# A change to a kernel

A Trainium2 kernel in raw Bass. Each change is traced through the code before it is run; then its result is given, and at the end why.

## The inputs

From the reference program:

~~~python
D_MODEL = 1024
BATCH = 1
SEQ = 512
DEPTH = 1
DEC_BATCH = 8
DEC_SEQ = 8
PAST_LEN = 4096
PAGE_SIZE = 128
HG_HEADS = 8
HG_DK = D_MODEL // HG_HEADS
HG_DV = HG_DK
HG_WIDTH = HG_HEADS * HG_DK
HG_CHUNK = 32
NSA_HEADS = 16
NSA_HD = D_MODEL // NSA_HEADS
NSA_KV_HEADS = 4
NSA_GROUP = NSA_HEADS // NSA_KV_HEADS
NSA_WIDTH = NSA_HEADS * NSA_HD
KV_WIDTH = NSA_KV_HEADS * NSA_HD
N_NSA_BRANCH = 3
CMP_BLOCK = 32
SEL_BLOCK = 64
SEL_TOPK = 8
WINDOW = 512
Q_BLOCK = 128
SEL_Q_BLOCK = 64
FORCE_BONUS = 1.0e4
ATT_SCALE = NSA_HD ** -0.5
N_BRANCH = 2
D_FF = 2816
CONV_W = 3
EPS = 1e-6
NEG = -1e30
IN_SPLITS = (HG_WIDTH,) * 4 + (NSA_WIDTH,) + (KV_WIDTH,) * 6 + (NSA_HEADS * N_NSA_BRANCH, N_BRANCH * D_MODEL)
IN_COLS = sum(IN_SPLITS)
IN_OFFSETS = [int(o) for o in np.cumsum(IN_SPLITS)[:-1]]
kernel_name = 'hybrid_hgrn2_nsa_convffn_step'
_drawn_inputs = setup_inputs
def setup_inputs(seed: int = 0) -> dict:
    key = jax.random.key(seed)
    ks = jax.random.split(key, 24)
    f32 = jnp.float32
    n_pages = PAST_LEN // PAGE_SIZE
    n_used = DEC_BATCH * n_pages
    n_pool = (5 * n_used + 3) // 4
    wb = min(WINDOW, PAST_LEN)
    nrm = lambda k, shape, s: jax.random.normal(k, shape, f32) * s
    page_table = jax.random.permutation(ks[0], n_pool)[:n_used].reshape(DEC_BATCH, n_pages).astype(jnp.int32)
    return {
        'x_prompt': nrm(ks[1], (BATCH, SEQ, D_MODEL), 1.0),
        'x_sample': nrm(ks[2], (DEC_BATCH, DEC_SEQ, D_MODEL), 1.0),
        'cache_cmp_kv': nrm(ks[3], (DEPTH, n_pool, PAGE_SIZE, 2, NSA_KV_HEADS, NSA_HD), 1.0),
        'cache_sel_kv': nrm(ks[4], (DEPTH, n_pool, PAGE_SIZE, 2, NSA_KV_HEADS, NSA_HD), 1.0),
        'page_table': page_table,
        'state_win_kv': nrm(ks[5], (DEPTH, DEC_BATCH, wb, 2, NSA_KV_HEADS, NSA_HD), 1.0),
        'state_hgrn': nrm(ks[6], (DEPTH, DEC_BATCH, HG_HEADS, HG_DK, HG_DV), 0.5),
        'state_conv': nrm(ks[7], (DEPTH, DEC_BATCH, CONV_W - 1, 2 * D_FF), 1.0),
        'w_in': nrm(ks[8], (DEPTH, D_MODEL, IN_COLS), D_MODEL ** -0.5),
        'hg_lb_logits': nrm(ks[9], (DEPTH + 1, HG_WIDTH), 0.1),
        'hg_norm_g': 1.0 + nrm(ks[10], (DEPTH, HG_DV), 0.05),
        'w_out': nrm(ks[11], (DEPTH, D_MODEL, D_MODEL), D_MODEL ** -0.5),
        'w_up': nrm(ks[12], (DEPTH, D_MODEL, 2 * D_FF), D_MODEL ** -0.5),
        'conv_w': nrm(ks[13], (DEPTH, CONV_W, 2 * D_FF), 0.5),
        'conv_b': nrm(ks[14], (DEPTH, 2 * D_FF), 0.01),
        'w_down': nrm(ks[15], (DEPTH, D_FF, D_MODEL), D_FF ** -0.5),
        'g_pre_mix': 1.0 + nrm(ks[16], (DEPTH, D_MODEL), 0.05),
        'g_post_mix': 1.0 + nrm(ks[17], (DEPTH, D_MODEL), 0.05),
        'g_pre_ffn': 1.0 + nrm(ks[18], (DEPTH, D_MODEL), 0.05),
        'g_post_ffn': 1.0 + nrm(ks[19], (DEPTH, D_MODEL), 0.05),
    }
def setup_inputs(seed=0):
    import zlib
    import numpy as np
    out = dict(_drawn_inputs(seed))
    spreads = {}
    factors = {'conv_b': 6.082}
    for name, (base, spread) in spreads.items():
        noise = np.random.default_rng([zlib.crc32(name.encode()), seed]).standard_normal(out[name].shape)
        drawn = base * np.exp(spread * noise) if base else spread * noise
        out[name] = __import__('jax').numpy.asarray(drawn.astype(out[name].dtype))
    for name, factor in factors.items():
        out[name] = (out[name] * factor).astype(out[name].dtype)
    return out
~~~

## The kernel

This version passes the check below. Parts that the changes do not touch are left out, as marked.

~~~python
import numpy as np
import concourse.bass as bass
from concourse import mybir
from contextlib import ExitStack
F32 = mybir.dt.float32
BF16 = mybir.dt.bfloat16
U32 = mybir.dt.uint32
I32 = mybir.dt.int32
ALU = mybir.AluOpType
ACT = mybir.ActivationFunctionType
AX = mybir.AxisListType
P = 128
D = 1024
T = 512
SB = 8
ST = 8
S = SB * ST
N = T + S
NHF = N // 2
KD = D // P
PT = T // P
TT = PT + 1
# ... lines 23 to 27 left out
NH, G, R, HD = 16, 4, 4, 64
KV = G * HD
BR = 3
CB = 32
PB = T // CB
NPG = 32
SELB = 64
NSB = NPG * P // SELB
# ... lines 36 to 40 left out
BONUS = 1.0e4
SCALE = HD ** -0.5
WB = 256
# ... lines 44 to 47 left out
NSLOT = 4
# ... lines 49 to 51 left out
U_NQ = U_CM + 1
U_NG = U_NQ + 8
# ... lines 54 to 57 left out
B_NG = B_NQ + 4
B_MG = B_NG + 1
B_WO = B_MG + 8
B_UP = B_WO + 4
B_DN = B_UP + NF
DN_T = [(0, 4), (4, 4), (8, 4), (12, 4), (16, 4), (20, 2)]
# ... lines 64 to 70 stand in the diff
        eng.wait_ge(semaphore, value)
def build(nc, x_p, x_s, cache_c, cache_s, ptab, win_kv, st_hg, st_cv, w_in, lb_lg, hg_g, w_out, w_up,
# ... lines 73 to 75 left out
    with ctx:
        def sb(name, shape, dt=F32):
            return ctx.enter_context(nc.sbuf_tensor(name, shape, dt))
        def sem(name):
            return ctx.enter_context(nc.semaphore(name))
        ident = sb("ident", [P, P])
        identb = sb("identb", [P, P], BF16)
        ones = sb("ones", [P, P])
        zerob = sb("zerob", [P, P], BF16)
# ... lines 85 to 96 left out
        rmat = sb("rmat", [P, G * ST])
        rmatT = sb("rmatT", [G * ST, P])
# ... lines 99 to 104 left out
        par = sb("par", [P, 33])
        cpar = sb("cpar", [P, 4, 2 * NF])
# ... lines 107 to 113 stand in the diff
        q8f = sb("q8f", [P, 1])
        pidx = sb("pidx", [P, SB, 8], U32)
# ... lines 116 to 120 left out
        ssm = sb("ssm", [P, 4])
        cfa = sb("cfa", [P, 4])
# ... lines 123 to 129 stand in the diff
            a = at[0] if start is None else start
            at[0] = a + n
            assert at[0] <= M, (at[0], M)
            return mem[:, a:a + n]
        hT = view(KD * N).rearrange("p (k n) -> p k n", n=N)
        a_ohg = at[0]
        ohg = view(KD * N).rearrange("p (k n) -> p k n", n=N)
        wring = view(NSLOT * KD * WB)
        wslot = [wring[:, s * KD * WB:(s + 1) * KD * WB] for s in range(NSLOT)]
        cmt = view(SB * 2 * KV).rearrange("p (b c) -> p b c", c=2 * KV)
# ... lines 140 to 156 left out
        s0s = [view(SB * P).rearrange("p (b v) -> p b v", v=P) for _ in range(2)]
        s1s = view(SB * P).rearrange("p (b v) -> p b v", v=P)
        at[0] = a_r
        xt = [view(D) for _ in range(2)]
# ... lines 161 to 166 stand in the diff
        kcz = view(4 * PB).rearrange("p (g e c) -> p g e c", g=2, e=2)
        qbd = view(SB * 2 * S).rearrange("p (b g q) -> p b g q", b=SB, g=2)
        a_vcz = at[0]
        vcz = view(G * R * HD).rearrange("p (g r d) -> p g r d", g=G, r=R)
# ... lines 171 to 173 left out
        pT = [view(T).rearrange("p (j t) -> p j t", t=P) for _ in range(4)]
        pcw = view(NH * PB).rearrange("p (h c) -> p h c", c=PB)
        pcm = view(NH * CB).rearrange("p (h c) -> p h c", c=CB)
        pcT = [view(T).rearrange("p (g t) -> p g t", t=P) for _ in range(2)]
        at[0] = a_d
# ... lines 179 to 190 stand in the diff
        kcs = view(2 * P).rearrange("p (g n) -> p g n", g=2)
        pTs.append(view(PGC * P).rearrange("p (j q) -> p j q", q=P))
        assert at[0] <= a_kvt + PT * 6 * KV
        at[0] = a_vcz
        psm, psg, pscT = view(P), view(P), [view(P) for _ in range(2)]
        pair, imp, imr, pen32 = view(NSB), view(NSB + 1), view(NSB + 1), view(NSB + 1)
        penq = [view(NSB + 1) for _ in range(2)]
# ... lines 198 to 224 left out
        ps = ctx.enter_context(nc.psum_tensor("ps", [P, 8, 512], F32))
        par_in = sem("par_in")
        pt_in = sem("pt_in")
# ... lines 228 to 238 left out
        proj = sem("proj")
# ... lines 240 to 245 left out
        idx_ok = sem("idx_ok")
# ... lines 247 to 274 left out
        qbd_ok = sem("qbd_ok")
# ... lines 276 to 290 left out
        t_ok = sem("t_ok")
        pT_ok = sem("pT_ok")
# ... lines 293 to 298 stand in the diff
        es_ok = sem("es_ok")
        esc_ok = sem("esc_ok")
# ... lines 301 to 304 left out
        et_ok = sem("et_ok")
        epT_ok = sem("epT_ok")
        epv_ok = sem("epv_ok")
        eo_ok = sem("eo_ok")
        c1_ok = sem("c1_ok")
        c2_ok = sem("c2_ok")
        c3_ok = sem("c3_ok")
        c4_ok = sem("c4_ok")
        c5_ok = sem("c5_ok")
        c6_ok = sem("c6_ok")
        c7_ok = sem("c7_ok")
        c8_ok = sem("c8_ok")
        c9_ok = sem("c9_ok")
        c10_ok = sem("c10_ok")
        pq_ok = sem("pq_ok")
# ... lines 320 to 337 left out
        y_ok = sem("y_ok")
        y_out = sem("y_out")
# ... lines 340 to 346 stand in the diff
        w_up3 = w_up.rearrange("l (k p) c -> p (l k) c", p=P)
        w_dn3 = w_down.rearrange("l (k p) c -> p (l k) c", p=P)
# ... lines 349 to 393 left out
        def block_used(b):
# ... lines 395 to 402 left out
            if b < B_WO:
                return proj, U_MG + 2 * (b - B_MG) + 2
            if b < B_UP:
                return wo_ok, TT
            if b < B_DN:
# ... lines 408 to 430 stand in the diff
            return gp, e, gp * 4 + r
        @block.sync
        def _(sp):
            for k, a in enumerate((g_pm, g_pf)):
                sp.dma_start(prow[8 * k:8 * k + 8, :], a.rearrange("l (k p) -> (l k) p", p=P)).then_inc(par_in, 16)
            sp.dma_start(prow[16:32, :], lb_lg.rearrange("l (k p) -> (l k) p", p=P)).then_inc(par_in, 16)
# ... lines 437 to 443 stand in the diff
            def weights(b):
                if b >= NSLOT:
                    sp.wait_ge(*block_used(b - NSLOT))
                for dst, src in wcols(b):
                    sp.dma_start(dst, src).then_inc(w_in_s[b % NSLOT], 16)
            for b in range(B_MG):
                weights(b)
            sp.wait_ge(gate_ok, 1)
            sp.dma_start(gate_d, gate[0:S, PT, :]).then_inc(gate_out, 16)
            sp.wait_ge(gate_out, 16)
# ... lines 454 to 493 stand in the diff
                sp.dma_start(xr[i % 2][0:TR[i], :], xrows(i)).then_inc(xr_in[i % 2], 16)
            for b in range(B_UP, B_ALL):
                weights(b)
# ... lines 497 to 508 left out
        def _(pool):
            g = nc.gpsimd
            done = [0]
            def c(ins):
                ins.then_inc(const, 1)
                done[0] += 1
            for v, x in ((ident, 0.0), (ones, 1.0), (penf, 0.0), (hmask, 1.0), (hmask_s, 1.0), (scanm, 1.0),
# ... lines 516 to 521 stand in the diff
                                  channel_multiplier=mult))
            sel(ident[:, :], [[-1, P]], 0, 1, 1.0, ALU.not_equal)
# ... lines 524 to 539 left out
            pool.wait_ge(idx_ok, 1)
            gathers = [0]
            def gather(n):
                for _ in range(n):
# ... lines 544 to 546 left out
                    wait(pool, cg_used, k - 2)
                    b, q = divmod(k, 8)
                    pool.indirect_dma_start(cring[k % 3], None, cache_rows,
                                            bass.IndirectOffsetOnAxis(pidx[:, b, q:q + 1], 0)).then_inc(cg_in[k % 3], 16)
                    gathers[0] += 1
            gather(3)
            for h in range(HH + 1):
                if h < HH:
                    wait(pool, ohg_ok, h - 1)
                    pool.dma_start(s0s[h % 2], st_hg[0, :, h, :, :].rearrange("b k v -> k b v")).then_inc(s0_in[h % 2], 16)
                if h > 0:
# ... lines 558 to 560 left out
                    for i in range(PT):
                        wait(pool, u_ok, 6 * (o - 1) + i + 3 if i < 2 else 6 * o + i - 1)
                        g.tensor_tensor(vm[i % 2], vo[:, i, :].unsqueeze(1).to_broadcast([P, CPT, P]),
                                        cmask[:, :].unsqueeze(2).to_broadcast([P, CPT, P]), ALU.mult).then_inc(vm_ok, 1)
                    wait(pool, u_ok, 6 * o)
                    g.tensor_tensor(vms[0:S], vo[0:S, PT, :].unsqueeze(1).to_broadcast([S, SB, P]),
                                    cmask_s[:, :].unsqueeze(2).to_broadcast([S, SB, P]), ALU.mult).then_inc(vm_ok, 1)
# ... lines 568 to 573 left out
                    gather(8 - 4 * (h > 0))
# ... lines 575 to 591 stand in the diff
                for a in range(2):
# ... lines 593 to 598 left out
        def _(act):
            a = nc.scalar
            n_a = [0]
            def link(ins):
                ins.then_inc(a_dn, 1)
                n_a[0] += 1
                act.wait_ge(a_dn, n_a[0])
            a.preload_act_table_set("natural_log_exp_and_others")
            for q in range(4):
                act.dma_start(pti[q:P:4, :], ptab.rearrange("b j -> j b"), allow_slow_non_contiguous=True).then_inc(pt_in, 16)
            act.wait_ge(dconst, 1)
            a.activation(lbt[:, 1:3, :], lbt[:, 1:3, :], ACT.Exp).then_inc(actc, 1)
            def factor(rows, ss, rs):
                link(a.activation(rs, ss, ACT.Ln, scale=1.0 / D, bias=epsc[0:rows]))
                a.activation(rs, rs, ACT.Exp, scale=-0.5).then_inc(rs_ok, 1)
            act.wait_ge(const, NCST + 2)
# ... lines 615 to 619 left out
            def unit(u):
                act.wait_ge(proj, u + 1)
# ... lines 622 to 714 left out
            for u in range(U_NQ, U_NG):
                unit(u)
                a.activation(halves(nqT[:, u - U_NQ, :]), pu(u), ACT.Copy, scale=SCALE).then_inc(nq_ok, 1)
# ... lines 718 to 721 left out
            def c_exp(i):
                act.wait_ge(cms_ok, i + 1)
                a.activation(pcw, pcw, ACT.Exp).then_inc(cex_ok, 1)
            def c_evac(i):
                act.wait_ge(cpt_ok, i + 1)
                if i >= 2:
                    act.wait_ge(pv_ok, (i - 1) * NU // PT)
                a.activation(pcT[i % 2], ps[:, 7, :].rearrange("p (g t) -> p g t", t=P), ACT.Copy).then_inc(cpT_ok, 1)
            c_exp(0)
            for n in range(NU + TLAG):
                if n < NU:
# ... lines 733 to 735 left out
                    wait(act, t_ok, n - 3)
                    a.activation(pr[n % 4][:, 0:w], ps[:, n % 3, 0:w], ACT.Exp, bias=nmx[:, n % 4:n % 4 + 1],
                                 accum_out=ssm[:, n % 4:n % 4 + 1]).then_inc(p_ok, 1)
                m = n - TLAG
                if m >= 0:
# ... lines 741 to 744 left out
                    wait(act, pv_ok, m - 3)
                    a.activation(pT[m % 4][:, 0:i + 1, :], ps[:, 3 + m % 2, 0:(i + 1) * P].rearrange("p (j t) -> p j t", t=P),
                                 ACT.Copy).then_inc(pT_ok, 1)
                if n % (NU // PT) == NU // PT - 4 and n < NU - 4:
# ... lines 749 to 763 stand in the diff
                        act.wait_ge(enm_ok, b + 1)
                    for q, (o, n) in enumerate(PIECES[k]):
                        v = sc[b % 2][:, o:o + n]
                        ins = a.activation(v, v, ACT.Exp, bias=est[:, b % 2, 12 + (q > 0):13 + (q > 0)],
                                           accum_out=est[:, b % 2, 14 + k + (q > 0):15 + k + (q > 0)])
                if 4 in ks:
                    ins.then_inc(eex_ok, 1)
            act.wait_ge(pv_ok, NU)
            act.wait_ge(kvo_out, 16 * (5 + SB))
            act.wait_ge(qbd_ok, 1)
# ... lines 774 to 776 left out
            for s in range(NC * SB + LAG):
                b, c = divmod(s, NC)
                if b < SB and c <= NPC:
                    kq = b * (NPC + 1) + c
                    act.wait_ge(ek_ok, kq + 1)
                    if kq >= 2:
                        bb, cc = divmod(kq - 2, NPC + 1)
                        act.wait_ge(es_ok, NC * bb + cc + 1)
                    a.activation(kTs[kq % 2], ps[:, 0:2, :], ACT.Copy).then_inc(ekT_ok, 1)
                m = s - LAG
                if m >= 0:
                    bb, cc = divmod(m, NC)
                    act.wait_ge(et_ok, m + 1)
                    wait(act, epv_ok, m - 1)
                    src = ps[:, 4 + m % 2, :].rearrange("p (j q) -> p j q", q=P)
# ... lines 792 to 796 left out
                if b + 1 < SB:
                    if c == 3:
                        e_c2(b + 1)
                    if c == 5:
# ... lines 801 to 810 stand in the diff
                a.activation(halves(mgb[u % 2]), pu(u), ACT.Exp, scale=-1.0)\
                    .then_inc(mge_ok, 1)
            for i in range(TT):
# ... lines 814 to 816 left out
                link(a.activation(junk2[0:n].rearrange("p (a c) -> p a c", a=2), ps[0:n, 2 * w:2 * w + 2, :], ACT.Square,
                                  accum_out=st_ss[0:n, 1, i:i + 1]))
# ... lines 819 to 826 left out
            def f_out(j):
                act.wait_ge(cot_ok, j + 1)
                a.activation(cvo.rearrange("p (a c) -> p a c", a=2)[:, :, j * P:(j + 1) * P],
                             ps[0:NCO, 6 + j % 2, 0:2 * P].rearrange("p (a c) -> p a c", a=2), ACT.Copy).then_inc(cvo_ok, 1)
            for j in range(NF):
                act.wait_ge(cin_ok, j + 1)
                wait(act, g_ok, j - 1)
                wait(act, cog_ok, j - 1)
# ... lines 835 to 863 left out
        def _(dve):
# ... lines 865 to 869 left out
            def link(ins):
                mark(ins)
                dve.wait_ge(v_dn, n_v[0])
# ... lines 873 to 890 left out
            for r in range(R):
                v.tensor_copy(rmatT[:, :].rearrange("p (g r t) -> p g r t", g=G, r=R)[:, :, r, :], iv)
            link(v.tensor_copy(rep8[:, :].rearrange("p (h t) -> p h t", t=ST), ident[0:ST, 0:ST].unsqueeze(1).to_broadcast([ST, NH, ST])))
            dve.wait_ge(pt_in, 80)
            v.tensor_scalar(q8i[:, :], q8i[:, :], 24, None, ALU.bitwise_and)
# ... lines 896 to 901 stand in the diff
            dve.wait_ge(actc, 1)
            link(v.tensor_tensor(lbt[:, 0, :], lbt[:, 1, :], lbt[:, 2, :], ALU.add))
# ... lines 904 to 911 left out
            def norm_tile(i):
                n = TR[i]
                dve.wait_ge(rs_ok, i + 1)
                wait(dve, xtr_ok, i - 1)
                v.tensor_scalar(xn[i % 2][0:n, :], xt[i % 2][0:n, :], st_rs[0:n, 0, i:i + 1], None, ALU.mult).then_inc(xn_ok, 1)
            def tile_out(i, pairn, gcol, count):
                n = TR[i]
                dve.wait_ge(xtr_ok, count)
                src = ps[:, 2 * pairn:2 * pairn + 2, :].rearrange("p a (k n) -> p (a k) n", n=P)[:, :, 0:n]
# ... lines 921 to 969 left out
            def kq(h):
# ... lines 971 to 1046 left out
            for gp in range(2):
                for e in range(2):
                    for r in range(R):
                        src = nqT[64 * e:64 * e + 64, 4 * gp + r, T:N].rearrange("p (b t) -> p b t", t=ST)
# ... lines 1051 to 1071 left out
            def c_probs(i):
# ... lines 1073 to 1078 left out
                wait(dve, cpt_ok, i)
                v.tensor_tensor(pcm[:, :, 0:PB], pcw, cst1[:, 2, :].unsqueeze(2).to_broadcast([P, NH, PB]), ALU.mult).then_inc(cpr_ok, 1)
            def pair_out(k):
                i, hp = divmod(k, NH // 2)
                dve.wait_ge(pv_ok, 4 * (k + 1))
# ... lines 1084 to 1087 left out
            for n in range(NU + VLAG + 1):
                if n < NU:
                    i, h, br = UNITS[n]
                    dve.wait_ge(sc_ok, n + 1)
                    wait(dve, p_ok, n - 3)
                    v.tensor_reduce(nmx[:, n % 4:n % 4 + 1], ps[:, n % 3, 0:(i + 1) * P], AX.X, ALU.max, negate=True).then_inc(nm_ok, 1)
                m = n - 1
                if 0 <= m < NU:
# ... lines 1096 to 1098 left out
                    wait(dve, pn_ok, m - 3)
# ... lines 1100 to 1103 left out
                q = NU // PT
                if n % q == q - 6 and n < NU - 6:
                    c_scores(n // q + 1)
                if n % q == q - 3 and n < NU - 3:
# ... lines 1108 to 1114 stand in the diff
                link(v.tensor_scalar(psm, psm, cst2[:, 2:3], None, ALU.mult))
                wait(dve, c7_ok, b)
                v.tensor_scalar(psg, psm, gateq[:, b, 0:1], 1.0 / CB, ALU.mult, ALU.mult)
                pv2 = psm.rearrange("p (s c) -> p s c", c=2)
                v.tensor_tensor(pair, pv2[:, :, 0], pv2[:, :, 1], ALU.add).then_inc(c6_ok, 1)
            def e_c8(b):
                q = G * ST
                dve.wait_ge(c7_ok, b + 1)
# ... lines 1123 to 1142 stand in the diff
            dve.wait_ge(kvo_out, 16 * (5 + SB))
            dve.wait_ge(gq_in, 16 * NH)
# ... lines 1145 to 1147 left out
            e_c10(0)
# ... lines 1149 to 1159 stand in the diff
                        link(v.tensor_tensor(w[:, c * 512:(c + 1) * 512].rearrange("p (s k) -> p s k", k=SELB),
                                             bank.rearrange("p (s k) -> p s k", k=SELB),
                                             penq[b % 2][:, 8 * c:8 * c + 8].unsqueeze(2).to_broadcast([P, 8, SELB]), ALU.add))
                        v.tensor_reduce(x[:, c:c + 1], w[:, c * 512:(c + 1) * 512], AX.X, ALU.max).then_inc(esc_ok, 1)
                    elif c == NPC:
                        v.tensor_tensor(w[:, SELW:SELW + ST], bank[:, 0:ST], pen8[:, 1, :], ALU.add)
                        link(v.tensor_copy(w[:, SELW + ST:SELW + WIN], bank[:, ST:WIN]))
                        v.tensor_reduce(x[:, 10:11], w[:, SELW:SELW + WIN], AX.X, ALU.max).then_inc(esc_ok, 1)
                    else:
                        mark(v.tensor_tensor(w[:, NPG * P:SELW], bank[:, 0:S], pnew[:, b, :], ALU.add))
                        link(v.tensor_tensor(w[:, SELW + WIN:SCW], bank[:, S:2 * S], pnew[:, b, :], ALU.add))
                        mark(v.tensor_reduce(x[:, 8:9], w[:, NPG * P:SELW], AX.X, ALU.max))
                        v.tensor_reduce(x[:, 11:12], w[:, SELW + WIN:SCW], AX.X, ALU.max).then_inc(esc_ok, 1)
# ... lines 1173 to 1179 stand in the diff
                    link(v.reciprocal(y[:, 20:21], y[:, 20:21]))
                    link(v.reciprocal(y[:, 21:22], y[:, 19:20]))
                    v.tensor_tensor(y[:, 20:22], y[:, 20:22], gateq[:, b - 1, 1:3], ALU.mult).then_inc(ecf_ok, 1)
                if b + 1 < SB:
# ... lines 1184 to 1186 left out
                        e_c6(b + 1)
                    if c == 7:
# ... lines 1189 to 1197 stand in the diff
                    for r in range(R):
                        h = 4 * (2 * gp + e) + r
                        d = 64 * (h % 2)
                        src = osb if h % 2 == e else ps[:, 0, :].rearrange("p (b g q) -> p b g q", b=SB, g=2)
# ... lines 1202 to 1204 left out
            for u in range(U_MG, U_UP):
# ... lines 1206 to 1213 left out
                else:
                    if k == KD:
                        dve.wait_ge(ons_ok, 1)
                        dve.wait_ge(u_hT, KD)
                    link(v.tensor_tensor(m, onsa[:, j, :], m, ALU.mult))
                    v.tensor_tensor(ohg[:, j, :], ohg[:, j, :], m, ALU.add).then_inc(u_hT, 1)
            dve.wait_ge(par_in, 16 * 8)
            for i in range(TT + 1):
                if i < TT:
# ... lines 1223 to 1226 left out
                    wait(dve, xtr_ok, TT + i - 1)
# ... lines 1228 to 1261 left out
            for i in range(TT):
# ... lines 1263 to 1266 left out
                for h in range(2):
                    src = fo[0:n, i, :] if h == 0 else ps[0:n, (TT + i) % 8, :]
# ... lines 1269 to 1276 left out
        def _(pe):
            t = nc.tensor
            def weights(b):
                pe.wait_ge(w_in_s[b % NSLOT], landed[b])
# ... lines 1281 to 1383 left out
            def h_out(h):
# ... lines 1385 to 1387 left out
                for i in range(PT):
                    pe.wait_ge(st_ok, 5 * h + i + 1)
                    t.matmul(ps[:, 7, i * P:(i + 1) * P], vv[:, i, :], att[:, i, :], start=True, stop=False,
                             skip_group_check=True)
# ... lines 1392 to 1472 left out
            def values(m):
# ... lines 1474 to 1486 left out
                for j in range(i + 1):
                    mm = t.matmul(out, kvt[:, j, c0:c0 + HD], pT[m % 4][:, j, :], start=False, stop=(br == 1 and j == i),
                                  skip_group_check=True)
                mm.then_inc(pv_ok, 1)
# ... lines 1491 to 1496 left out
            for n in range(NU + VLAG):
                if n < NU:
# ... lines 1499 to 1501 left out
                    wait(pe, p_ok, n - 2)
                    wait(pe, nm_ok, n - 2)
# ... lines 1504 to 1508 left out
                if 0 <= m < NU:
# ... lines 1510 to 1513 left out
                    wait(pe, pT_ok, m - 1)
# ... lines 1515 to 1519 left out
                    values(m)
# ... lines 1521 to 1559 stand in the diff
                                          start=False, stop=False, skip_group_check=True)
# ... lines 1561 to 1565 left out
                mm.then_inc(epv_ok, 1)
            pe.wait_ge(on_ok, PT * NH // 2)
            pe.wait_ge(qbd_ok, 1)
# ... lines 1569 to 1572 left out
            pe.wait_ge(p_ok, NU)
            for s in range(NC * SB + LAG):
                b, c = divmod(s, NC)
                m = s - LAG
                bb, cc = divmod(m, NC)
                keys = b < SB and c <= NPC
# ... lines 1579 to 1584 stand in the diff
                            mm = t.transpose(ps[:, gp, j * P:(j + 1) * P], kring[kq % NKR][:, j, gp * P:(gp + 1) * P], ident[:, :])
                    mm.then_inc(ek_ok, 1)
                if m >= 0:
                    pe.wait_ge(epn_ok, NP * bb + min(cc // 2, NP - 1) + 1)
                    wait(pe, epT_ok, m - 1)
# ... lines 1590 to 1596 left out
                    mm.then_inc(et_ok, 1)
                if m >= 1:
                    e_values(m - 1)
                if b < SB:
                    wait(pe, esc_ok, s - 1)
                    for gp in range(2):
                        out = ps[64 * gp:64 * gp + 64, 2 + s % 2, :]
                        if keys:
                            if gp == 0:
                                pe.wait_ge(ekT_ok, kq + 1)
# ... lines 1607 to 1704 left out
def kernel(**inputs):
# ... lines 1706 to 1709 left out
    for name in _INS:
        a = np.ascontiguousarray(inputs[name])
        arrays[f"in_{name}"] = a
        args.append(nc.dram_tensor(f"in_{name}", a.shape, mybir.dt.from_np(a.dtype), kind="ExternalInput").ap())
    for i, shape in enumerate(_OUTS):
        args.append(nc.dram_tensor(f"out_{i}", shape, F32, kind="ExternalOutput").ap())
# ... lines 1716 to 1718 left out
~~~

## The check

Each version is built for the chip and then run in the instruction-level simulator with its race detector on. The run must end, and the outputs must be finite and agree with the reference within bounds. A version can fail by a data race, a semaphore race, a deadlock, NaN or inf, wrong values, a read of memory that it has not written, or a refusal by the build. The simulator fills memory that was never written with NaN and refuses most reads of bytes that still belong to an earlier tile.

## Change 1, to the kernel above

~~~diff
--- before.py
+++ after.py
@@ -64,7 +64,9 @@
 PGC = 4
 NPC = NPG // PGC
 NC = NPC + 2
-LAG = NC + 3
+LAG = NC + 6
+K_POOL = (0, 1, 2)
+KAHEAD, VAHEAD = 4, 3
 NKR, NVR = 6, 5
 def wait(eng, semaphore, value):
     if value > 0:
@@ -107,7 +109,9 @@
         lbt = sb("lbt", [P, 4, HH])
         lb = sb("lb", [P, HH])
         oml = sb("oml", [P, HH])
-        ptb = sb("ptb", [1, SB * NPG], I32)
+        q4i = sb("q4i", [P, 1], I32)
+        q4f = sb("q4f", [P, 1])
+        sidx = sb("sidx", [P, SB * NPG], U32)
         pti = sb("pti", [P, SB], I32)
         ptf = sb("ptf", [P, SB])
         q8i = sb("q8i", [P, 1], I32)
@@ -123,7 +127,7 @@
         cst1 = sb("cst1", [P, 3, NH])
         est = sb("est", [P, 2, 32])
         cst2 = sb("cst2", [P, 4])
-        M = 48960
+        M = 48892
         mem = sb("mem", [P, M])
         at = [0]
         def view(n, start=None):
@@ -161,6 +165,7 @@
         xn = [view(D) for _ in range(2)]
         junk = view(D)
         crow = view(4 * P).rearrange("p (a c) -> p a c", c=P)
+        ptb, ptc = view(SB * NPG).bitcast(I32), view(SB * NPG)
         at[0] = a_r
         onsa = view(KD * N).rearrange("p (k n) -> p k n", n=N)
         kT = view(4 * N).rearrange("p (b g n) -> p b g n", b=2, g=2)
@@ -179,12 +184,12 @@
         SELW = NPG * P + S
         SCW = SELW + WIN + S
         sc = [view(SCW), None]
-        NEAR = 3
-        ering = [view(PGC * KV).rearrange("p (g c) -> p g c", c=KV) for _ in range(NEAR)]
+        nr = NSLOT * KD * WB // (PGC * KV)
+        ering = [wring[:, s * PGC * KV:(s + 1) * PGC * KV].rearrange("p (g c) -> p g c", c=KV)
+                 for s in [(B_MG % NSLOT * (nr // NSLOT) + i) % nr for i in range(nr)]]
+        ering += [view(PGC * KV).rearrange("p (g c) -> p g c", c=KV) for _ in range(NKR + NVR - len(ering))]
         kTs = [view(2 * PGC * P).rearrange("p (g n) -> p g n", g=2) for _ in range(2)]
         pTs = [view(PGC * P).rearrange("p (j q) -> p j q", q=P)]
-        ering += [wring[:, s * PGC * KV:(s + 1) * PGC * KV].rearrange("p (g c) -> p g c", c=KV)
-                  for s in range(NKR + NVR - NEAR)]
         kring, vring = ering[0:NKR], ering[NKR:]
         sc[1] = view(SCW, a_kvt)
         osb = view(SB * 2 * G * ST).rearrange("p (b g q) -> p b g q", b=SB, g=2)
@@ -293,6 +298,7 @@
         pv_ok = sem("pv_ok")
         on_ok = sem("on_ok")
         pg_k = [sem(f"pg_k{i}") for i in range(NKR)]
+        pg_g = [sem(f"pg_g{i}") for i in range(NKR)]
         pg_v = [sem(f"pg_v{i}") for i in range(NVR)]
         ek_ok = sem("ek_ok")
         ekT_ok = sem("ekT_ok")
@@ -340,7 +346,7 @@
         win_out = sem("win_out")
         gate_d = nc.dram_tensor("gate_scratch", (S, NH * BR), F32, kind="Internal").ap()
         cache_rows = cache_c.rearrange("l n (q r) h g d -> (l n q) (r h g d)", r=4)
-        pages = cache_s.rearrange("l n r h g d -> (l n) r h (g d)")
+        pool_rows = cache_s.rearrange("l n r h g d -> (l n r h) (g d)")
         winr = win_kv.rearrange("l b w h g d -> (l b) w h (g d)")
         w_in3 = w_in.rearrange("l (k p) c -> p (l k) c", p=P)
         w_out3 = w_out.rearrange("l (k p) c -> p (l k) c", p=P)
@@ -408,23 +414,25 @@
                 return proj, U_UP + 2 * (b - B_UP) + 2
             h, q = divmod(b - B_DN, len(DN_T))
             return (dn_ok, TT * (h + 1)) if q == len(DN_T) - 1 else (dnb_ok, (len(DN_T) - 1) * h + q + 1)
-        def cbank(b):
-            return ps[:, 6 + (b + 1) % 2, :]
+        cbank = ps[:, 7, :]
+        obank = ps[:, 6, :]
         block = ctx.enter_context(nc.Block())
         UNITS = [(i, h, br) for i in range(PT) for h in range(NH) for br in range(2)]
         NU = len(UNITS)
         TLAG, VLAG = 3, 5
         NP = 5
         PIECES = [[(2 * 512 * k, 1024)] for k in range(4)] + [[(NPG * P, S), (SELW, WIN + S)]]
-        kland, kcount = [], [0] * NKR
-        for kq in range(SB * (NPC + 1)):
-            kcount[kq % NKR] += 16 * (PGC if kq % (NPC + 1) < NPC else 1)
-            kland.append(kcount[kq % NKR])
-        vland, vcount = [], [0] * NVR
-        for kq in range(SB * (NPC + 1)):
-            vcount[kq % NVR] += 16 * (PGC if kq % (NPC + 1) < NPC else 1)
-            vland.append(vcount[kq % NVR])
-        NCST = 27
+        def lands(ring, pages, window):
+            n = []
+            for kq in range(SB * (NPC + 1)):
+                n.append((n[kq - ring] if kq >= ring else 0) + 16 * (pages if kq % (NPC + 1) < NPC else window))
+            return n
+        kland, gland = lands(NKR, PGC - len(K_POOL), 1), lands(NKR, len(K_POOL), 0)
+        vland = lands(NVR, PGC, 1)
+        def v_used(kq):
+            bb, cc = divmod(kq - NVR, NPC + 1)
+            return NC * bb + cc + 1
+        NCST = 28
         WSEQ = [("wo", 0)] + [x for i in range(1, TT) for x in (("wo", i), ("tr", i - 1))] + [("tr", TT - 1)]
         def head(h):
             gp, e, r = h // 8, (h // 4) % 2, h % 4
@@ -437,7 +445,7 @@
             sp.dma_start(prow[32:33, :], hg_g).then_inc(par_in, 16)
             sp.dma_start(crow[0:2 * NF, 0:3, :], conv_w.rearrange("l w (c p) -> (l c) w p", p=P)).then_inc(par_in, 16)
             sp.dma_start(crow[0:2 * NF, 3, :], conv_b.rearrange("l (c p) -> (l c) p", p=P)).then_inc(par_in, 16)
-            sp.dma_start(ptb[:, :], ptab.rearrange("(o b) j -> o (b j)", o=1)).then_inc(pt_in, 16)
+            sp.dma_start(ptb[:, :], ptab.rearrange("(o b) j -> o (b j)", o=1).to_broadcast([P, SB * NPG])).then_inc(pt_in, 16)
             for i in range(TT):
                 wait(sp, xn_ok, i - 1)
                 sp.dma_start(xt[i % 2][0:TR[i], :], xrows(i)).then_inc(x_in[i % 2], 16)
@@ -454,40 +462,50 @@
             for h in range(NH):
                 sp.dma_start(gateq[h * ST:(h + 1) * ST, :, :],
                              gate_d.rearrange("(b t) c -> t b c", t=ST)[:, :, h * BR:(h + 1) * BR]).then_inc(gq_in, 16)
-            sp.wait_ge(pt_in, 80)
+            def e_load(kq, what, pages):
+                b, c = divmod(kq, NPC + 1)
+                ring, sems = ((kring, pg_k), (vring, pg_v))[what]
+                slot, signal = ring[kq % len(ring)], sems[kq % len(ring)]
+                if c == NPC:
+                    sp.dma_start(slot, winr[b].rearrange("(j p) h c -> p j h c", p=P)[:, :, what, :]).then_inc(signal, 16)
+                    return
+                i = b * NPG + c * PGC + pages[0]
+                regs = nc.values_load_multi_w_load_instructions(
+                    sidx[0:1, i:i + len(pages)], engines=[sp.engine], min_val=0, max_val=2 * P * (cache_s.shape[1] - 1),
+                    skip_runtime_bounds_check_because="page indices")[1]
+                for j, v in zip(pages, regs):
+                    sp.dma_start(slot[:, j, :], pool_rows[bass.ds(v, 2 * P), :].rearrange("(r h) c -> r h c", h=2)[:, what, :])\
+                      .then_inc(signal, 16)
+            K_SP = [j for j in range(PGC) if j not in K_POOL]
+            sp.wait_ge(idx_ok, 1)
             sp.wait_ge(proj, U_NG + 1)
+            for kq in range(KAHEAD):
+                e_load(kq, 0, K_SP)
             sp.wait_ge(pv_ok, NU)
             sp.wait_ge(qbd_ok, 1)
-            def page(b, j):
-                return sp.value_load(ptb[0:1, b * NPG + j:b * NPG + j + 1], min_val=0, max_val=cache_s.shape[1] - 1)
-            def loads(kq, ring, sems, what):
-                b, c = divmod(kq, NPC + 1)
-                slot = kq % len(ring)
-                if c < NPC:
-                    for j in range(PGC):
-                        p = page(b, c * PGC + j)
-                        sp.dma_start(ring[slot][:, j, :], pages[bass.ds(p, 1), :, what, :].rearrange("n r c -> (n r) c")).then_inc(sems[slot], 16)
-                else:
-                    sp.dma_start(ring[slot][:, :, :], winr[b].rearrange("(j p) h c -> p j h c", p=P)[:, :, what, :])\
-                      .then_inc(sems[slot], 16)
-            VD = 15
-            for kq in range(SB * (NPC + 1) + VD):
-                if kq < SB * (NPC + 1):
-                    wait(sp, ek_ok, kq - NKR + 1)
-                    loads(kq, kring, pg_k, 0)
-                m = kq - VD
-                if m >= 0:
-                    if m >= NVR:
-                        bb, cc = divmod(m - NVR, NPC + 1)
-                        sp.wait_ge(epv_ok, NC * bb + cc + 1)
-                    loads(m, vring, pg_v, 1)
+            for s in range(NC * SB + LAG):
+                b, c = divmod(s + KAHEAD, NC)
+                if b < SB and c <= NPC:
+                    kq = b * (NPC + 1) + c
+                    if kq >= KAHEAD:
+                        wait(sp, ek_ok, kq - NKR + 1)
+                        e_load(kq, 0, K_SP)
+                b, c = divmod(s + VAHEAD - LAG, NC)
+                if 0 <= b < SB and c <= NPC:
+                    kq = b * (NPC + 1) + c
+                    if kq >= NVR:
+                        sp.wait_ge(epv_ok, v_used(kq))
+                    e_load(kq, 1, list(range(PGC)))
+            sp.wait_ge(ek_ok, SB * (NPC + 1))
+            for b in range(B_MG, B_MG + NKR // 2):
+                weights(b)
             sp.wait_ge(epv_ok, NC * SB)
             sp.wait_ge(eo_ok, SB)
             sp.wait_ge(ons_ok, 1)
             sp.dma_start(gqm, g_qm.to_broadcast([P, D])).then_inc(par_in, 16)
             sp.dma_start(gqf, g_qf.to_broadcast([P, D])).then_inc(par_in, 16)
             sp.dma_start(cvi, st_cv.rearrange("l b w c -> (l b w) c")).then_inc(cvi_in, 16)
-            for b in range(B_MG, B_UP):
+            for b in range(B_MG + NKR // 2, B_UP):
                 weights(b)
             for i in range(TT):
                 wait(sp, x1_ok, i - 1)
@@ -516,6 +534,7 @@
                          (cmask, 1.0), (cmask_s, 1.0), (cm01, 1.0), (c16, 0.0), (epsc, EPS), (pnew, NEG), (zerob, 0.0)):
                 c(g.memset(v[:], x))
             c(g.iota(q8i[:, :], [[0, 1]], base=0, channel_multiplier=8))
+            c(g.iota(q4i[:, :], [[0, 1]], base=0, channel_multiplier=2))
             pool.wait_ge(const, done[0])
             def sel(v, pattern, base, mult, fill, op=ALU.is_ge):
                 c(g.affine_select(out=v, in_=v, pattern=pattern, compare_op=op, fill=fill, base=base,
@@ -575,17 +594,38 @@
             for b in range(SB):
                 pool.dma_start(win_s[0, b, 0:WIN - ST].rearrange("w h g d -> w (h g d)"),
                                win_kv[0, b, ST:WIN].rearrange("w h g d -> w (h g d)")).then_inc(win_out, 16)
+            def e_gather(kq):
+                b, c = divmod(kq, NPC + 1)
+                for j in K_POOL:
+                    i = b * NPG + c * PGC + j
+                    pool.indirect_dma_start(kring[kq % NKR][:, j, :], None, pool_rows,
+                                            bass.IndirectOffsetOnAxis(sidx[:, i:i + 1], 0)).then_inc(pg_g[kq % NKR], 16)
+            pool.wait_ge(proj, U_NG + 1)
+            for kq in range(KAHEAD):
+                e_gather(kq)
             for n, (i, h, br) in enumerate(UNITS):
                 pool.wait_ge(cf_ok, n + 1)
                 v = pr[n % 4][:, 0:(i + 1) * P]
                 g.tensor_scalar(v, v, cfa[:, n % 4:n % 4 + 1], None, ALU.mult).then_inc(pn_ok, 1)
-            for b in range(SB):
+            def e_scale(b, pieces):
                 pool.wait_ge(ecf_ok, b + 1)
-                for k, piece in enumerate(PIECES):
-                    for q, (a, n) in enumerate(piece):
+                for k in pieces:
+                    for q, (a, n) in enumerate(PIECES[k]):
                         v = sc[b % 2][:, a:a + n]
                         ins = g.tensor_scalar(v, v, est[:, b % 2, 20 + (q > 0):21 + (q > 0)], None, ALU.mult)
                     ins.then_inc(epn_ok, 1)
+            pool.wait_ge(pv_ok, NU)
+            pool.wait_ge(qbd_ok, 1)
+            for s in range(NC * SB + LAG):
+                b, c = divmod(s + KAHEAD, NC)
+                if b < SB and c < NPC:
+                    kq = b * (NPC + 1) + c
+                    if kq >= KAHEAD:
+                        wait(pool, ek_ok, kq - NKR + 1)
+                        e_gather(kq)
+                b, c = divmod(s, NC)
+                if b > 0 and 5 <= c <= 7:
+                    e_scale(b - 1, ([0, 1], [2], [3, 4])[c - 5])
             for j in range(NF):
                 pool.wait_ge(ext_ok, j + 1)
                 wait(pool, cot_ok, j - 1)
@@ -749,15 +789,15 @@
                     c_exp(n // (NU // PT) + 1)
             def e_c2(b):
                 act.wait_ge(c1_ok, b + 1)
-                a.activation(kcs, cbank(b)[:, 0:2 * P].rearrange("p (g n) -> p g n", g=2), ACT.Copy, scale=1.0 / CB).then_inc(c2_ok, 1)
+                a.activation(kcs, cbank[:, 0:2 * P].rearrange("p (g n) -> p g n", g=2), ACT.Copy, scale=1.0 / CB).then_inc(c2_ok, 1)
             def e_c5(b):
                 act.wait_ge(c4_ok, b + 1)
-                a.activation(psm, cbank(b)[:, 256:384], ACT.Exp, bias=cst2[:, 0:1], accum_out=cst2[:, 1:2]).then_inc(c5_ok, 1)
+                a.activation(psm, cbank[:, 256:384], ACT.Exp, bias=cst2[:, 0:1], accum_out=cst2[:, 1:2]).then_inc(c5_ok, 1)
             def e_c7(b):
                 act.wait_ge(c7_ok, b + 1)
                 if b >= 2:
                     act.wait_ge(epv_ok, NC * (b - 2) + 1)
-                a.activation(pscT[b % 2], cbank(b)[:, 384:512], ACT.Copy).then_inc(c10_ok, 1)
+                a.activation(pscT[b % 2], cbank[:, 384:512], ACT.Copy).then_inc(c10_ok, 1)
             def e_exp(b, ks):
                 for k in ks:
                     if k == 0:
@@ -801,10 +841,8 @@
                         e_c5(b + 1)
                     if c == 7:
                         e_c7(b + 1)
-                if c == NC - 1 and b < SB:
-                    e_exp(b, [0, 1])
-                if c == 0 and 0 < b <= SB:
-                    e_exp(b - 1, [2, 3, 4])
+                if c < 4 and 0 < b <= SB:
+                    e_exp(b - 1, [c] if c < 3 else [3, 4])
             for u in range(U_MG, U_UP):
                 unit(u)
                 wait(act, u_hT, u - U_MG - 1)
@@ -896,6 +934,9 @@
             link(v.tensor_copy(ptf[:, :], pti[:, :]))
             link(v.tensor_copy(q8f[:, :], q8i[:, :]))
             link(v.tensor_scalar(ptf[:, :], ptf[:, :], 32.0, q8f[:, 0:1], ALU.mult, ALU.add))
+            link(v.tensor_copy(q4f[:, :], q4i[:, :]))
+            link(v.tensor_copy(ptc, ptb))
+            v.tensor_scalar(sidx[:, :], ptc, 2.0 * P, q4f[:, 0:1], ALU.mult, ALU.add)
             for q in range(8):
                 ins = v.tensor_scalar(pidx[:, :, q], ptf[:, :], float(q), None, ALU.add)
             ins.then_inc(idx_ok, 1)
@@ -1108,7 +1149,7 @@
                     c_probs(n // q + 1)
             def e_c4(b):
                 dve.wait_ge(c3_ok, b + 1)
-                v.tensor_reduce(cst2[:, 0:1], cbank(b)[:, 256:384], AX.X, ALU.max, negate=True).then_inc(c4_ok, 1)
+                v.tensor_reduce(cst2[:, 0:1], cbank[:, 256:384], AX.X, ALU.max, negate=True).then_inc(c4_ok, 1)
             def e_c6(b):
                 dve.wait_ge(c5_ok, b + 1)
                 link(v.reciprocal(cst2[:, 2:3], cst2[:, 1:2]))
@@ -1123,20 +1164,20 @@
                 dve.wait_ge(c10_ok, b + 1)
                 wait(dve, c9_ok, b)
                 v.memset(imp[0:q, NSB:NSB + 1], BONUS)
-                v.tensor_copy(imp[0:q, 1:NSB], cbank(b)[0:q, 1:NSB])
-                link(v.tensor_scalar(imp[0:q, 0:1], cbank(b)[0:q, 0:1], BONUS, None, ALU.add))
+                v.tensor_copy(imp[0:q, 1:NSB], cbank[0:q, 1:NSB])
+                link(v.tensor_scalar(imp[0:q, 0:1], cbank[0:q, 0:1], BONUS, None, ALU.add))
                 link(v.max(out=est[0:q, 0, 24:32], in_=imp[0:q, :]))
                 link(v.match_replace(out=imr[0:q, :], in_to_replace=est[0:q, 0, 24:32], in_values=imp[0:q, :], imm_value=-1.0))
                 link(v.tensor_tensor(pen32[0:q, :], imr[0:q, :], imp[0:q, :], ALU.is_equal))
                 v.tensor_scalar(pen32[0:q, :], pen32[0:q, :], NEG, None, ALU.mult).then_inc(c8_ok, 1)
             def e_c10(b):
                 dve.wait_ge(c9_ok, b + 1)
-                v.tensor_copy(penq[b % 2], cbank(b)[:, 64:64 + NSB + 1]).then_inc(pq_ok, 1)
+                v.tensor_copy(penq[b % 2], cbank[:, 64:64 + NSB + 1]).then_inc(pq_ok, 1)
                 dve.wait_ge(pq_ok, b + 1)
             def e_out(b):
                 dve.wait_ge(epv_ok, NC * (b + 1))
                 for e in range(2):
-                    src = ps[64 * e:64 * e + 64, 6 + b % 2, 0:P].rearrange("p (g q) -> p g q", g=2)
+                    src = obank[64 * e:64 * e + 64, 0:P].rearrange("p (g q) -> p g q", g=2)
                     ins = v.tensor_copy(osb[64 * e:64 * e + 64, b, :, :], src[:, :, e * R * ST:(e + 1) * R * ST])
                 ins.then_inc(eo_ok, 1)
             dve.wait_ge(pv_ok, NU)
@@ -1149,11 +1190,14 @@
             for s in range(NC * SB + LAG + 1):
                 b, c = divmod(s, NC)
                 w = sc[b % 2]
+                m = s - LAG - 1
+                if m >= 0 and m % NC == NC - 1:
+                    e_out(m // NC)
                 if b < SB:
                     x = est[:, b % 2, :]
                     dve.wait_ge(es_ok, s + 1)
-                    if c == 0 and b >= 2:
-                        dve.wait_ge(et_ok, NC * (b - 1))
+                    if b >= 2:
+                        dve.wait_ge(et_ok, s - 2 * NC + 1)
                     dve.wait_ge(v_dn, n_v[0])
                     bank = ps[:, 2 + s % 2, :]
                     if c < NPC:
@@ -1173,7 +1217,7 @@
                         dve.wait_ge(esc_ok, s + 1)
                         v.tensor_reduce(x[:, 12:13], x[:, 0:9], AX.X, ALU.max, negate=True)
                         v.tensor_reduce(x[:, 13:14], x[:, 10:12], AX.X, ALU.max, negate=True).then_inc(enm_ok, 1)
-                if c == 1 and 0 < b <= SB:
+                if c == 4 and 0 < b <= SB:
                     y = est[:, (b - 1) % 2, :]
                     dve.wait_ge(eex_ok, b)
                     link(v.tensor_reduce(y[:, 20:21], y[:, 14:19], AX.X, ALU.add))
@@ -1189,9 +1233,6 @@
                         e_c8(b + 1)
                     if c == 9:
                         e_c10(b + 1)
-                m = s - LAG - 1
-                if m >= 0 and m % NC == NC - 1:
-                    e_out(m // NC)
             dve.wait_ge(sw_ok, 1)
             for e in range(2):
                 for gp in range(2):
@@ -1521,39 +1562,37 @@
                 if n % q == q - 6 and n < NU - 6:
                     c_scores(n // q + 1)
             def e_c1(b):
-                wait(pe, eo_ok, b - 2)
+                wait(pe, pq_ok, b)
                 for gp in range(2):
-                    mm = t.transpose(cbank(b)[:, gp * P:(gp + 1) * P], cmt[:, b, gp * P:(gp + 1) * P], ident[:, :])
+                    mm = t.transpose(cbank[:, gp * P:(gp + 1) * P], cmt[:, b, gp * P:(gp + 1) * P], ident[:, :])
                 mm.then_inc(c1_ok, 1)
             def e_c3(b):
                 pe.wait_ge(c2_ok, b + 1)
                 for gp in range(2):
-                    mm = t.matmul(cbank(b)[64 * gp:64 * gp + 64, 256:384], qbd[:, b, gp, :], kcs[:, gp, :], start=True, stop=True)
+                    mm = t.matmul(cbank[64 * gp:64 * gp + 64, 256:384], qbd[:, b, gp, :], kcs[:, gp, :], start=True, stop=True)
                 mm.then_inc(c3_ok, 1)
             def e_c7(b):
                 pe.wait_ge(c6_ok, b + 1)
-                t.transpose(cbank(b)[:, 384:512], psg, ident[:, :])
-                t.matmul(cbank(b)[0:G * ST, 0:NSB], rmat[:, :], pair, start=True, stop=True).then_inc(c7_ok, 1)
+                t.transpose(cbank[:, 384:512], psg, ident[:, :])
+                t.matmul(cbank[0:G * ST, 0:NSB], rmat[:, :], pair, start=True, stop=True).then_inc(c7_ok, 1)
             def e_c9(b):
                 pe.wait_ge(c8_ok, b + 1)
-                t.matmul(cbank(b)[:, 64:64 + NSB + 1], rmatT[:, :], pen32[0:G * ST, :], start=True, stop=True).then_inc(c9_ok, 1)
+                t.matmul(cbank[:, 64:64 + NSB + 1], rmatT[:, :], pen32[0:G * ST, :], start=True, stop=True).then_inc(c9_ok, 1)
             def e_values(m):
                 bb, cc = divmod(m, NC)
-                ob = 6 + bb % 2
                 if cc == 0:
-                    wait(pe, eo_ok, bb - 1)
+                    wait(pe, eo_ok, bb)
                     pe.wait_ge(c10_ok, bb + 1)
-                    pe.wait_ge(pq_ok, min(bb + 2, SB))
-                    t.matmul(ps[:, ob, 0:P], identb[:, :], zerob[:, :], start=True, stop=False, skip_group_check=True)
+                    t.matmul(obank[:, 0:P], identb[:, :], zerob[:, :], start=True, stop=False, skip_group_check=True)
                     for gp in range(2):
-                        t.matmul(ps[:, ob, gp * S:(gp + 1) * S], cmt[:, bb, KV + gp * P:KV + (gp + 1) * P],
+                        t.matmul(obank[:, gp * S:(gp + 1) * S], cmt[:, bb, KV + gp * P:KV + (gp + 1) * P],
                                  pscT[bb % 2][:, gp * S:(gp + 1) * S], start=False, stop=False, skip_group_check=True)
                 pe.wait_ge(epT_ok, m + 1)
                 if cc <= NPC:
                     vq = bb * (NPC + 1) + cc
                     pe.wait_ge(pg_v[vq % NVR], vland[vq])
                 for gp in range(2):
-                    out = ps[:, ob, gp * S:(gp + 1) * S]
+                    out = obank[:, gp * S:(gp + 1) * S]
                     if cc <= NPC:
                         for j in range(PGC):
                             mm = t.matmul(out, vring[vq % NVR][:, j, gp * P:(gp + 1) * P], pTs[m % 2][:, j, gp * S:(gp + 1) * S],
@@ -1579,6 +1618,7 @@
                 kq = b * (NPC + 1) + c
                 if keys:
                     pe.wait_ge(pg_k[kq % NKR], kland[kq])
+                    pe.wait_ge(pg_g[kq % NKR], gland[kq])
                     wait(pe, ekT_ok, kq)
                     for gp in range(2):
                         for j in range(PGC):
~~~

### Trace

1. Hunks in order.
 - Constants: LAG goes from 13 to 16 (NC = 10, NPC = 8); K_POOL, KAHEAD = 4 and VAHEAD = 3 are new.
 - SBUF: q4i, q4f and sidx are added, ptb leaves `sb`, M loses 68 words.
 - ptb and ptc become views behind crow at `a_r`.
 - ering: eight slots in wring come first, rotated to start at block slot `B_MG % NSLOT`; three views follow.
 - Semaphores pg_g; DRAM view pool_rows.
 - cbank is fixed to PSUM bank 7 and obank to bank 6; `lands` and `v_used` are added; NCST is 28.
 - SP: ptb broadcast, new K/V schedule, three weight blocks issued early.
 - Pool: iota q4i, K gathers of pages 0..2, e_scale inside the loop.
 - ACT: e_exp spread over c = 0..3.
 - DVE: sidx arithmetic, e_out first, per-chunk et_ok wait, coefficients at c == 4.
 - PE: e_c1 waits pq_ok, e_values waits `eo_ok, bb`, and a pg_g wait is added.

2. Index values. `sidx = ptc * 2.0 * P + q4f`, with q4f = 2p. pool_rows flattens (l n r h), so row page*256 + 2p + 0 is the K row of token p. With 320 pages the largest value is below 81,920, exact in fp32. SP reads `sidx[0:1, i:...]`, partition 0, giving page*256; `bass.ds(v, 2 * P)` covers one page and `[:, what, :]` picks K or V, [128, 256]. The gather writes `kring[...][:, j, :]`, also [128, 256]. The same bytes are addressed as before.

3. Who writes sidx before its readers? DVE waits pt_in 80 (four ACT DMAs plus SP's broadcast), links q4f and ptc, writes sidx, then the eight pidx writes; the last increments idx_ok. The Trainium skill's PSUM page calls the VectorE queue strict FIFO, so sidx precedes that increment. SP has `sp.wait_ge(idx_ok, 1)` and Pool waited it before its first gather. q4i is written before Pool's own `pool.wait_ge(const, done[0])`, hence before the selects that build ident, which DVE reads earlier. One more `c(...)` call matches 27 to 28.

4. Could a later tenant of `a_r` overwrite ptb or ptc first? ptb lies at a_r + 5632. Pool's gathers and s0s loads follow idx_ok. Projection evacuations follow hT, which needs DVE's norm_tile after this arithmetic in DVE order. No earlier writer is printed. Closed as far as printed.

5. Early K loads into wring. nr = 4*8*256/1024 = 8, two per weight slot. kring 0..5 are slots B_MG, B_MG+1, B_MG+2 (mod 4); vring 0,1 the fourth; vring 2..4 are views. Previous tenants are blocks B_MG-4..B_MG-1, the last four before B_MG, ending in B_NG. Both SP and Pool wait `proj, U_NG + 1`. The ring cannot reload a slot before block_used, so these are the final users. kq 0..3 land in weight slots no attention unit touches. The vring views are first written after `pv_ok, NU` and `qbd_ok`, the same gate the three near views had. Closed.

6. Counts. kq = 0: SP one page, pg_k 16; Pool three, pg_g 48. kq = 8 is a window: pg_k[2] = 32, gland = n[2] + 0 = 48, already reached. Slot reuse: the load of kq = 6 waits ek_ok 1 on both SP and Pool, and PE waited pg_k and pg_g for kq = 0 before transposing. An increment for kq+6 cannot help meet kq's wait, and each wait demands the full total. The DMA page's warning about a shared semaphore is thus met.

7. Does SP deadlock? At its s = 0 it loads index 4; index 9 (c = 9) is skipped at s = 5. V index 0 goes at s = 13. V kq = 5 at s = 18 waits epv_ok 1, made at PE s = 17 (m = 1). PE at s needs SP's s-4, whose K wait concerns index about s-6 and whose V wait concerns PE iteration about s-5. The last trip s = 95 asks V index 82, past 79. No cycle.

8. Pool loop: e_scale(0) at s = 15, 16, 17 waits ecf_ok 1. DVE gives it at s = 14 after eex_ok, from ACT s = 13. PE first needs epn_ok at s = 16 (m = 0) and epn 3 at s = 20. By Pool s = 15, K index 17 is issued, ahead of PE s = 14. Last: e_scale(7) at s = 85..87, inside 96. Closed.

9. Score buffer reuse. DVE at s = 20 overwrites chunk 0 of sc[0] after et_ok 1; PE made that at s = 16. At s = 29 et_ok 10 comes from PE s = 25. The transpose waited epn, so exp and scaling precede it. est columns 20, 21 for batch 2 are rewritten at s = 34, after DVE waited et_ok 10, which implies epn 5. Ordered.

10. e_out and obank. e_out(0) at DVE s = 26 waits epv_ok 10, from e_values(9) at PE s = 26, placed before that iteration's scores. It needs epT 10 from ACT s = 25. e_values(10) at PE s = 27 waits eo_ok 1. The last, e_out(7), falls at DVE s = 96, the final trip of 97. The PE loop ends at m = 79 and e_values(78); the trailing call is left out, but this does not depend on LAG.

11. cbank on one bank. e_c1(b) waits pq_ok b, DVE's last read; DVE's e_c8 waited c10_ok, so ACT's read of 384:512 is also over. Inside a batch c1..c10 alternate engines strictly, so no two engines meet in bank 7. obank now holds no other group, so removing the pq_ok wait in e_values loses nothing.

12. pscT: ACT e_c7(2) at s = 17 waits epv_ok 1, made at PE s = 17 before the scores. That needs epT 1 from ACT s = 16, already issued. No cycle.

13. Early weights. `sp.wait_ge(ek_ok, SB * (NPC + 1))` frees kring 0..5 entirely, and blocks B_MG..B_MG+2 take exactly those three slots; the fourth waits for epv. SBUF is ordered. A side effect: six units of the gate projection are no longer held behind `eo_ok` and `ons_ok` through SP's queue. DVE still reads `ps[:, 0, :]` and osb after sw_ok. Can PE write bank 0 in unit U_MG, or ACT write mgb over osb, before ons_ok? The definitions of pu and mgb and PE's waits there are left out. The risk stays open, without a printed fault.

14. Space: sb grows by q4i and q4f plus sidx against ptb's 1 KiB reservation, offset by 272 bytes off M. Whether the largest `at[0]` fits 48892 cannot be formed.

15. Weighing: no printed line gives a wrong count, cycle or unordered access. The riskiest printed access is Pool's and SP's early writing of K pages into the weight ring, closed by `proj, U_NG + 1`. The remaining risk is a race in bank 0 or osb at the first gate units (step 13). The forecast is a pass.

Verdict before the run: it passes the check (chance of passing: 66 in 100).

### Result

The version deadlocked.

~~~text
DeadlockException: Deadlock detected!
simulate(): machine quiescent with 30 timeline(s) still parked — deadlock:
  core 0 I-10433: parked on SemWait { wait: SyncWait { sync_type: semaphore, id: 228, ant_name: Some("sg_ok"), wait_mode: sem_ge_imm, wait_value: Some(2), wait_reg: None }, receive_overhead_ns: 7 }
  core 0 I-17372: parked on SemWait { wait: SyncWait { sync_type: semaphore, id: 230, ant_name: Some("cog_ok"), wait_mode: sem_ge_imm, wait_value: Some(1), wait_reg: None }, receive_overhead_ns: 29 }
  core 0 I-3271: parked on SemWait { wait: SyncWait { sync_type: semaphore, id: 117, ant_name: Some("proj"), wait_mode: sem_ge_imm, wait_value: Some(86), wait_reg: None }, receive_overhead_ns: 0 }
[cut]
~~~

## Trying a fix

The printed lines show waits on sg_ok 2, cog_ok 1 and proj 86; the rest is cut. Names of this kind, with Pool's `ext_ok` loop next in its queue, place the others likely in the feed-forward part, short of Pool's output. The change's Pool loop runs s = 0..95, because LAG = 16 and NC * SB = 80. Its guard `if b > 0 and 5 <= c <= 7:` has no upper bound. At s = 95, `divmod` gives b = 9, c = 5, so Pool calls `e_scale(8, [0, 1])` and waits for ecf_ok 9. DVE makes only eight, under `0 < b <= SB`. Pool therefore never reaches `ext_ok`. The repair must bound b by SB; shortening the loop would work, but ACT and DVE already carry this guard. The other printed loops are bounded.

~~~diff
--- before.py
+++ after.py
@@ -625,5 +625,5 @@
                         e_gather(kq)
                 b, c = divmod(s, NC)
-                if b > 0 and 5 <= c <= 7:
+                if 0 < b <= SB and 5 <= c <= 7:
                     e_scale(b - 1, ([0, 1], [2], [3, 4])[c - 5])
             for j in range(NF):
~~~

With the bound, e_scale runs for batches 0 to 7 only, at s = 15..17 up to 85..87, which gives the same 40 epn_ok increments that PE waits for. At s = 95 Pool does nothing and goes on to `ext_ok`. No count or space changes. The remaining risk is a fault that the stop hid: a late race around the early weight blocks, or wrong values from the new page loads. The decode traffic ran through, so a pass is the likelier outcome. Chance of passing: 82 in 100.

The patched version passed the check.

The run confirms that bounding b by SB removes the stop and that no second fault hid behind it in the simulator; the patched version was not run on a chip. The patch cures the fault: it drops one call without work or producer, adds no order and gives up no part of the change. Placing the parked waits in the feed-forward part was a guess at left-out lines, marked "likely". No other printed place needs mending.

## Why change 1 failed

The deciding rule comes from the code: a wait for at least a count never passes when the count lies above the total of all increments. Before the change the loop `for b in range(SB):` protected these lines, because it bounded b by itself. A chip would hang too; the Trainium skill's page on debugging hangs lists unsatisfiable semaphore waits as a cause.

The trace in hindsight. Step 8 went wrong. It wrote "Last: e_scale(7) at s = 85..87, inside 96. Closed." It ran the last useful call, not the last trip, and assumed that nothing after s = 87 passed the guard. Setting the guard beside ACT's and DVE's `0 < b <= SB` would have shown the missing limit.

Step 7 did look at SP's last trip, s = 95; the same trip was not run for Pool. Step 15's "no printed line gives a wrong count, cycle or unordered access" falls with step 8.

The open risk of step 13, early gate weights against bank 0 and osb, lies in lines that the patched version keeps, and that version passed.

To carry over. When a per-batch loop is folded into a pipelined loop with a drain tail, evaluate each guard at the loop's very last trip, and compare the highest value waited for with the producer's total number of increments.
